# A change to a kernel

A Trainium2 kernel in Tile for eight cores. Each change is traced through the code before it is run; then its result is given, and at the end why.

## The inputs

From the reference program:

~~~python
D_MODEL = 2048
BATCH = 1
SEQ = 1024
DEPTH = 1
N_MIXERS = 4
MIX_WIDTH = D_MODEL
RMS_EPS = 1e-6
NEG_INF = -1e30
S5_GROUP = 16
S5_GROUPS = MIX_WIDTH // S5_GROUP
S5_STATE = 64
S5_DT_MIN = 1e-3
S5_DT_MAX = 1e-1
DIFF_HEADS = 16
DIFF_HEAD_DIM = MIX_WIDTH // (2 * DIFF_HEADS)
Q_BLOCK = 128
MOBA_HEADS = 16
MOBA_HEAD_DIM = MIX_WIDTH // MOBA_HEADS
MOBA_BLOCK = 256
MOBA_TOPK = 3
MOBA_Q_CHUNK = 16
SWA_Q_HEADS = 32
SWA_KV_HEADS = 4
SWA_HEAD_DIM = MIX_WIDTH // SWA_Q_HEADS
SWA_WINDOW = 128
kernel_name = 'hybrid_s5_diff_moba_swa_trunk'
_drawn_inputs = setup_float32
def setup_float32(seed: int = 0) -> dict:
    key = jax.random.key(0)
    ks = jax.random.split(key, 32)
    f32 = jnp.float32
    d, e = D_MODEL, MIX_WIDTH
    n_a, n_b, n_c, n_d = (_n_layers_of(0), _n_layers_of(1), _n_layers_of(2), _n_layers_of(3))
    g, p, c = S5_GROUPS, S5_STATE, S5_GROUP
    def nrm(k, shape, scale):
        return jax.random.normal(k, shape, f32) * scale
    swa_cols = SWA_Q_HEADS * SWA_HEAD_DIM + 2 * SWA_KV_HEADS * SWA_HEAD_DIM + e
    n_idx = jnp.arange(p, dtype=f32)
    return {
        'x': nrm(ks[0], (BATCH, SEQ, d), 1.0),
        'pre_norm': 1.0 + nrm(ks[1], (DEPTH, d), 0.02),
        'post_norm': 1.0 + nrm(ks[2], (DEPTH, d), 0.02),
        's5_w_in': nrm(ks[3], (n_a, d, 2 * e), d ** -0.5),
        's5_a_re': -0.5 + nrm(ks[4], (n_a, g, p), 0.01),
        's5_a_im': math.pi * n_idx + nrm(ks[5], (n_a, g, p), 0.01),
        's5_log_dt': jax.random.uniform(ks[6], (n_a, g), f32, math.log(S5_DT_MIN), math.log(S5_DT_MAX)),
        's5_b_re': nrm(ks[7], (n_a, g, p, c), (2 * c) ** -0.5),
        's5_b_im': nrm(ks[8], (n_a, g, p, c), (2 * c) ** -0.5),
        's5_c_re': nrm(ks[9], (n_a, g, c, p), 0.5),
        's5_c_im': nrm(ks[10], (n_a, g, c, p), 0.5),
        's5_d': nrm(ks[11], (n_a, e), 1.0),
        's5_w_glu': nrm(ks[12], (n_a, e, e), e ** -0.5),
        's5_b_glu': nrm(ks[13], (n_a, e), 0.01),
        's5_w_out': nrm(ks[14], (n_a, e, d), e ** -0.5),
        'diff_w_in': nrm(ks[15], (n_b, d, 4 * e), d ** -0.5),
        'diff_lq1': nrm(ks[16], (n_b, DIFF_HEAD_DIM), 0.1),
        'diff_lk1': nrm(ks[17], (n_b, DIFF_HEAD_DIM), 0.1),
        'diff_lq2': nrm(ks[18], (n_b, DIFF_HEAD_DIM), 0.1),
        'diff_lk2': nrm(ks[19], (n_b, DIFF_HEAD_DIM), 0.1),
        'diff_subln': 1.0 + nrm(ks[20], (n_b, 2 * DIFF_HEAD_DIM), 0.02),
        'diff_w_out': nrm(ks[21], (n_b, e, d), e ** -0.5),
        'moba_w_in': nrm(ks[22], (n_c, d, 4 * e), d ** -0.5),
        'moba_w_out': nrm(ks[23], (n_c, e, d), e ** -0.5),
        'swa_w_in': nrm(ks[24], (n_d, d, swa_cols), d ** -0.5),
        'swa_sinks': nrm(ks[25], (n_d, SWA_Q_HEADS), 0.5),
        'swa_w_out': nrm(ks[26], (n_d, e, d), e ** -0.5),
    }
def setup_float32(seed=0):
    import zlib
    import numpy as np
    out = dict(_drawn_inputs(seed))
    spreads = {}
    factors = {'post_norm': 3.904, 's5_a_re': 8.0, 's5_b_glu': 8.0}
    for name, (base, spread) in spreads.items():
        noise = np.random.default_rng([zlib.crc32(name.encode()), seed]).standard_normal(out[name].shape)
        drawn = base * np.exp(spread * noise) if base else spread * noise
        out[name] = jnp.asarray(drawn.astype(out[name].dtype))
    for name, factor in factors.items():
        out[name] = (out[name] * factor).astype(out[name].dtype)
    return out
def setup_inputs():
    return {k: jnp.asarray(v).astype(jnp.bfloat16) for k, v in setup_float32(0).items()}
~~~

## The kernel

This version passes the check below.

~~~python
import math
import ml_dtypes
import numpy as np
from concourse import bass, mybir
from concourse.libnrt import PhysicalAddress, get_dma_mask_from_physical, logical_to_physical_core_id
AF = mybir.ActivationFunctionType
OP = mybir.AluOpType
BF = mybir.dt.bfloat16
F32 = mybir.dt.float32
CORES = ("core_a", "core_b", "hbm")
GROUPS = [list(range(8))]
P = 128
EPS = 1e-6
MAGIC = 12582912.0
TWO_PI = 6.283185
N_LO = -7
PW = 258
PIECES = (1, 1, 2, 4, 4, 2, 2)
def input_shard_spec():
    return {
        "s5_a_re": (None, CORES, None),
        "s5_a_im": (None, CORES, None),
        "s5_log_dt": (None, CORES),
        "s5_b_re": (None, CORES, None, None),
        "s5_b_im": (None, CORES, None, None),
        "s5_c_re": (None, CORES, None, None),
        "s5_c_im": (None, CORES, None, None),
        "s5_d": (None, CORES),
        "s5_b_glu": (None, CORES),
        "post_norm": (None, CORES),
        "s5_w_glu": (None, None, CORES),
        "s5_w_out": (None, None, CORES),
    }
def _consts():
    i = np.arange(P)
    mask = (i[None, :] // 16 >= i[:, None] // 16).astype(np.float32)
    swap = np.zeros((P, P))
    swap[i, (i + 64) % P] = 1.0
    cb = np.concatenate([np.eye(P), mask, swap, np.ones((P, P))], axis=1).astype(ml_dtypes.bfloat16)
    sg = np.where(i < 64, 1.0, -1.0)[:, None]
    cf = np.concatenate(
        [
            np.tile(np.arange(P), (P, 1)),
            np.tile(np.arange(N_LO, N_LO + 16), (P, 1)),
            sg,
            -sg,
            TWO_PI * sg,
            np.full((P, 1), math.pi / 2),
            np.full((P, 1), EPS),
            np.full((P, 1), -0.5),
        ],
        axis=1,
    ).astype(np.float32)
    return cb, cf
def kernel(tc, ins, outs):
    nc = tc.nc
    with (
        tc.sbuf_pool(name="big", bufs=1) as big,
        tc.sbuf_pool(name="sm", bufs=1) as sm,
        tc.psum_pool(name="psum", bufs=1) as psum,
        tc.manual_schedule(),
    ):
        _body(tc, nc, ins, outs, big, sm, psum)
def _body(tc, nc, ins, outs, big, sm, psum):
    V, S, G, T, SY = nc.vector, nc.scalar, nc.gpsimd, nc.tensor, nc.sync
    def at(off, shape, dt, name):
        return big.tile(shape, dt, name=name, offset=off)
    def K(shape, dt, name, bufs=1):
        return sm.tile(shape, dt, name=name, tag=name, bufs=bufs)
    def ps(tag, bufs=1, dt=F32):
        return psum.tile([P, 512 if dt == F32 else 1024], dt, name=tag, tag=tag, bufs=bufs)
    def tt(out, a, b, op, eng=V):
        eng.tensor_tensor(out=out, in0=a, in1=b, op=op)
    def ts(out, a, s1, o0, s2=None, o1=OP.bypass, eng=V):
        if s2 is None:
            eng.tensor_scalar(out=out, in0=a, scalar1=s1, scalar2=None, op0=o0)
        else:
            eng.tensor_scalar(out=out, in0=a, scalar1=s1, scalar2=s2, op0=o0, op1=o1)
    def bc_in(ap, n):
        return ap.unsqueeze(2).to_broadcast([P, ap.shape[1], n])
    def bc_out(ap, n):
        return ap.unsqueeze(1).to_broadcast([P, n, ap.shape[1]])
    pid = SY.partition_id()
    cb_np, cf_np = _consts()
    cb_d = nc.inline_tensor(cb_np, name="cb")
    cf_d = nc.inline_tensor(cf_np, name="cf")
    w_u = at(0, [P, 16, 256], BF, "w_u")
    w_z = at(8192, [P, 16, 256], BF, "w_z")
    w_g = at(16384, [P, 16, 256], BF, "w_g")
    gT = at(24576, [P, 2, 1024], BF, "gT")
    sz = at(28672, [P, 2, 1024], BF, "sz")
    GA = 32768
    aw = at(GA, [P, 16, 128], F32, "aw")
    ar = at(GA + 8192, [P, 16, 128], F32, "ar")
    prod1 = at(GA + 16384, [P, 16, 128], BF, "prod1")
    prod2 = at(GA + 20480, [P, 16, 128], BF, "prod2")
    BtT = at(GA + 24576, [P, 16, 128], BF, "BtT")
    dD = at(GA + 28672, [P, 16, 128], BF, "dD")
    HA = 65536
    h_all, off = [], HA
    for i, n in enumerate(PIECES):
        w = n * 128 + (2 if i == len(PIECES) - 1 else 0)
        h_all.append(at(off, [P, 8, w], BF, f"h_all{i}"))
        off += 16 * w
    where = [(i, j) for i, n in enumerate(PIECES) for j in range(n)]
    SS = 99328
    x_own = at(SS, [P, 2048], BF, "x_own")
    h_mine = at(SS + 4096, [P, 2050], BF, "h_mine")
    UT = at(SS + 8256, [P, 16, 128], BF, "UT")
    COS = at(SS + 12352, [P, 16, 128], BF, "COS")
    SIN = at(SS + 16448, [P, 16, 128], BF, "SIN")
    ON = at(SS + 20544, [P, 16, 128], BF, "ON")
    O2 = at(SS + 24640, [P, 16, 128], BF, "O2")
    M0 = at(SS + 28736, [P, 16, 128], BF, "M0")
    Bt = at(SS + 32832, [P, 16, 192], BF, "Bt")
    rhoT = at(SS + 38976, [P, 16, 128], F32, "rhoT")
    SW = SS + 47168
    XR = 157056
    xo = XR + 16384
    names = ("wP", "rP", "eP", "sP", "cP", "Pr", "Pi", "BB1", "BB2", "bt1", "bt2")
    wP, rP, eP, sP, cP, Pr, Pi, BB1, BB2, bt1, bt2 = (
        at(xo + 1024 * i, [P, 16, 16], BF if n.startswith("BB") else F32, n) for i, n in enumerate(names)
    )
    BC = at(xo + 11264, [P, 512], BF, "BC")
    C1 = at(xo + 12288, [P, 16, 16], BF, "C1")
    C2 = at(xo + 12800, [P, 16, 16], BF, "C2")
    Er = at(XR, [P, 16, 15, 16], BF, "Er")
    Ei = at(XR + 7680, [P, 16, 15, 16], BF, "Ei")
    CC = at(xo + 14336, [P, 2, 128], BF, "CC")
    cb = K([P, 512], BF, "cb")
    cf = K([P, 150], F32, "cf")
    ident, mask, swap, ones = (cb[:, 128 * j : 128 * j + 128] for j in range(4))
    kio, nvec = cf[:, 0:128], cf[:, 128:144]
    sg, nsg, tpisg, halfpi, epsc, mhalf = (cf[:, 144 + j : 145 + j] for j in range(6))
    prmr = K([16, 5, 128], BF, "prmr")
    prm = K([P, 80], F32, "prm")
    dtb = K([P, 16], BF, "dtb")
    gain_o = K([P, 256], BF, "gain_o")
    zero = K([P, 512], BF, "zero")
    V.memset(zero[:], 0.0)
    S.dma_start(out=cb[:], in_=cb_d[:])
    S.dma_start(out=prmr[:, 2], in_=ins["pre_norm"][0].rearrange("(k p) -> k p", p=P))
    S.dma_start(
        out=prmr[:, 0].rearrange("g (h p) -> g h p", h=2),
        in_=ins["s5_a_re"][0].unsqueeze(1).to_broadcast([16, 2, 64]),
    )
    S.dma_start(
        out=prmr[:, 1].rearrange("g (h p) -> g h p", h=2),
        in_=ins["s5_a_im"][0].unsqueeze(1).to_broadcast([16, 2, 64]),
    )
    S.dma_start(out=dtb[:], in_=ins["s5_log_dt"][0:1, :].to_broadcast([P, 16]))
    G.dma_start(
        out=prmr[:, 3].rearrange("g (t c) -> g t c", t=8),
        in_=ins["s5_d"][0].rearrange("(g c) -> g c", c=16).unsqueeze(1).to_broadcast([16, 8, 16]),
    )
    G.dma_start(out=prmr[0:2, 4], in_=ins["s5_b_glu"][0].rearrange("(h p) -> h p", p=P))
    G.dma_start(out=cf[:], in_=cf_d[:])
    xk = ins["x"][0].rearrange("(k t) d -> k t d", t=8)
    for lo, hi in ((0, 512), (512, 1024), (1024, 2048)):
        SY.dma_start(
            out=x_own[:, lo:hi], in_=xk[:, bass.ds(pid, 1), lo:hi].rearrange("k o d -> k (o d)")
        )
    wiv = ins["s5_w_in"][0].rearrange("(k p) n -> p k n", p=P)
    def load_u(q):
        SY.dma_start(out=w_u[:, 4 * q : 4 * q + 4], in_=wiv[:, 4 * q : 4 * q + 4, bass.ds(pid * 256, 256)])
    def load_b():
        for lo, nm in ((0, "s5_b_re"), (64, "s5_b_im")):
            SY.dma_start(
                out=BC[lo : lo + 64, 0:256].rearrange("p (g c) -> p g c", g=16), in_=ins[nm][0].rearrange("g p c -> p g c")
            )
    def load_c():
        for lo, nm in ((0, "s5_c_re"), (64, "s5_c_im")):
            SY.dma_start(out=CC[:, :, lo : lo + 64], in_=ins[nm][0].rearrange("(h g) c p -> (g c) h p", h=2))
    load_u(0)
    def small(name, n=16):
        return K([P, n], F32, name)
    rho, v8, rA = small("rho"), small("v8"), small("rA", 8)
    lrdt, lrc, v, vr, tmp, mag1 = (small(n) for n in ("lrdt", "lrc", "v", "vr", "tmp", "mag1"))
    den, f1, f2, rden = (small(n) for n in ("den", "f1", "f2", "rden"))
    def prep_exponents():
        tt(lrdt[:], lr, dt[:], OP.mult)
        tt(v[:], li, dt[:], OP.mult)
        ts(lrc[:], lrdt[:], -10.0, OP.max)
        ts(v[:], v[:], 1.0 / (2 * math.pi), OP.mult)
        tt(eP[:], bc_in(lrc[:], 16), bc_out(nvec, 16), OP.mult)
        S.activation(eP[:], eP[:], AF.Exp)
        S.activation(mag1[:], lrdt[:], AF.Exp)
        S.activation(rho[:], lrc[:], AF.Exp, scale=8.0)
        ts(tmp[:], v[:], MAGIC, OP.add, MAGIC, OP.subtract)
        tt(den[:], lr, lr, OP.mult)
        tt(vr[:], v[:], tmp[:], OP.subtract)
        tt(f1[:], li, li, OP.mult)
        tt(wP[:], bc_in(vr[:], 16), bc_out(nvec, 16), OP.mult)
        ts(v8[:], vr[:], 8.0, OP.mult)
        ts(rP[:], wP[:], MAGIC, OP.add, MAGIC, OP.subtract)
        ts(tmp[:], v8[:], MAGIC, OP.add, MAGIC, OP.subtract)
        tt(rP[:], wP[:], rP[:], OP.subtract)
        S.activation(sP[:], rP[:], AF.Sin, scale=TWO_PI)
        S.activation(cP[:], rP[:], AF.Abs)
        S.activation(cP[:], cP[:], AF.Sin, scale=-TWO_PI, bias=halfpi)
        tt(v8[:], v8[:], tmp[:], OP.subtract)
        tt(den[:], den[:], f1[:], OP.add)
        ts(bglh[:], prm[:, 64:66], 0.5, OP.mult)
    def prep_powers():
        tt(aw[:], bc_in(v8[:], 128), bc_out(kio, 16), OP.mult, G)
        ts(ar[:], aw[:], MAGIC, OP.add, MAGIC, OP.subtract, G)
        tt(ar[:], aw[:], ar[:], OP.subtract, G)
        tt(dD[:], bc_out(ident, 16), bc_in(dcol, 128), OP.mult, G)
        G.tensor_copy(rhoT[:], bc_in(rho[:], 128))
        G.memset(rhoT[:, :, 127:128], 0.0)
        V.reciprocal(rden[:], den[:])
        tt(Pr[:], eP[:], cP[:], OP.mult)
        tt(Pi[:], eP[:], sP[:], OP.mult)
        for lo, hi in ((-N_LO, 8 - N_LO), (0, -N_LO)):
            for src, dst in ((Pr, Er), (Pi, Ei)):
                S.activation(dst[:, :, lo:hi], src[:, :, lo:hi].unsqueeze(3).to_broadcast([P, 16, hi - lo, 16]), AF.Copy)
        S.activation(aw[:], ar[:], AF.Abs)
        abr, abi, fr, fi, f3, f4 = (small(n) for n in ("abr", "abi", "fr", "fi", "f3", "f4"))
        tt(abr[:], mag1[:], cP[:, :, 1 - N_LO], OP.mult)
        tt(abi[:], mag1[:], sP[:, :, 1 - N_LO], OP.mult)
        ts(abr[:], abr[:], -1.0, OP.add)
        tt(f2[:], abi[:], li, OP.mult)
        tt(f1[:], abr[:], lr, OP.mult)
        tt(f3[:], abi[:], lr, OP.mult)
        tt(f4[:], abr[:], li, OP.mult)
        tt(fr[:], f1[:], f2[:], OP.add)
        tt(fi[:], f3[:], f4[:], OP.subtract)
        tt(fr[:], fr[:], rden[:], OP.mult)
        tt(fi[:], fi[:], rden[:], OP.mult)
        nsfr, nsfi, nfi = (small(n) for n in ("nsfr", "nsfi", "nfi"))
        ts(nsfr[:], fr[:], nsg, OP.mult)
        ts(nsfi[:], fi[:], nsg, OP.mult)
        ts(nfi[:], fi[:], -1.0, OP.mult)
        return fr, nsfr, nsfi, nfi
    def prep_c():
        pt = ps("tr", 2, BF)
        for hh in range(2):
            T.transpose(pt[:, 128 * hh : 128 * hh + 128], CC[:, hh, :], ident)
        V.tensor_copy(BC[:, 256:512], pt[:, 0:256])
    def prep_bb(fr, nsfr, nsfi, nfi):
        pt = ps("sc", 2)
        T.matmul(pt[:], lhsT=swap, rhs=BC[:], start=True, stop=True)
        g3 = lambda a: a.rearrange("p (g c) -> p g c", g=16)
        B1, B2 = g3(BC[:, 0:256]), g3(pt[:, 0:256])
        tt(bt1[:], bc_in(fr[:], 16), B1, OP.mult)
        tt(bt2[:], bc_in(nsfi[:], 16), B2, OP.mult)
        tt(BB1[:], bt1[:], bt2[:], OP.add)
        tt(bt1[:], bc_in(nfi[:], 16), B1, OP.mult)
        tt(bt2[:], bc_in(nsfr[:], 16), B2, OP.mult)
        tt(BB2[:], bt1[:], bt2[:], OP.add)
        ts(C1[:], g3(BC[:, 256:512]), sg, OP.mult)
        ts(C2[:], g3(pt[:, 256:512]), -1.0, OP.mult)
    def table(out, c1, c2, n0, step):
        i0 = n0 - N_LO
        sl = slice(i0, i0 + 8) if step > 0 else slice(i0, i0 - 8 if i0 - 8 >= 0 else None, -1)
        v4 = [p_[:].rearrange("p g (t c) -> p g t c", t=8) for p_ in (prod1, prod2)]
        for o_, e_, c_ in ((v4[0], Er, c1), (v4[1], Ei, c2)):
            tt(o_, e_[:, :, sl], c_[:].unsqueeze(2).to_broadcast([P, 16, 8, 16]), OP.mult)
        tt(out[:], prod1[:], prod2[:], OP.add)
    def prep_bt():
        for q in range(2):
            pt = ps("tr", 2, BF)
            for j in range(8):
                T.transpose(pt[:, 128 * j : 128 * j + 128], BtT[:, 8 * q + j], ident)
            ptv = pt[:].rearrange("p (g s) -> p g s", g=8)
            S.activation(Bt[:, 8 * q : 8 * q + 8, 64:192], ptv, AF.Copy)
            S.activation(Bt[:, 8 * q : 8 * q + 8, 0:64], ptv[:, :, 64:128], AF.Copy)
    def prep_rot():
        S.activation(COS[:], aw[:], AF.Sin, scale=-TWO_PI, bias=halfpi)
    def prep_rot2():
        S.activation(SIN[:], ar[:], AF.Sin, scale=tpisg)
    warm = ps("sc", 2)
    for _ in range(9):
        T.matmul(warm[:], lhsT=zero[:, 0:128], rhs=zero[:], start=True, stop=True)
    jk = K([P, 1], F32, "jk")
    S.activation(jk[:], zero[:, 0:1], AF.Exp)
    pp = ps("sc", 2, BF)
    for j, n in ((2, 16), (0, 16), (1, 16), (3, 16), (4, 2)):
        T.transpose(pp[:, 16 * j : 16 * j + n], prmr[0:n, j], ident[0:n, 0:n])
    V.tensor_copy(prm[:, 0:66], pp[:, 0:66])
    lr, li, gain_f, dcol = (prm[:, 16 * j : 16 * j + 16] for j in range(4))
    ssq = K([P, 2], F32, "ssq")
    ms = K([P, 1], F32, "ms")
    rst = K([P, 1], F32, "rst")
    dt = K([P, 16], F32, "dt")
    S.activation(dt[:], dtb[:], AF.Exp)
    bglh = K([P, 2], F32, "bglh")
    xt = {}
    for first, n, tag in ((0, 1, "acc0"), (1, 1, "acc1"), (2, 2, "acc2"), (4, 4, "acc3"), (8, 4, "tr"), (12, 4, "tr")):
        xt[first] = ps(tag, 2 if tag == "tr" else 1, BF)
        for j in range(n):
            T.transpose(
                xt[first][:, 128 * j : 128 * j + 128], x_own[:, 128 * (first + j) : 128 * (first + j) + 128], ident
            )
    def h_act(first, n):
        for j in range(n):
            k = first + j
            S.activation(
                h_mine[:, 128 * k : 128 * k + 128], xt[first][:, 128 * j : 128 * j + 128], AF.Copy,
                scale=gain_f[:, k : k + 1],
            )
    def h_dve(first, n):
        V.tensor_tensor(
            out=h_mine[:, 128 * first : 128 * (first + n)].rearrange("p (k c) -> p k c", k=n),
            in0=xt[first][:, 0 : 128 * n].rearrange("p (k c) -> p k c", k=n),
            in1=bc_in(gain_f[:, first : first + n], 128), op=OP.mult,
        )
    with tc.collective(replica_groups=GROUPS, shared_outs=[h[:] for h in h_all], sems=len(PIECES)) as cc:
        def send_h(i):
            k = sum(PIECES[:i])
            last = i == len(PIECES) - 1
            cc.remote_dma_broadcast_einops(
                h_all[i][:], h_mine[:, 128 * k : 128 * (k + PIECES[i]) + (2 if last else 0)],
                remote_sem=cc.sems[i], repeat="R p f -> S p R f",
            )
        h_act(0, 1)
        send_h(0)
        h_dve(1, 1)
        send_h(1)
        h_dve(2, 2)
        send_h(2)
        G.memset(CC[:, 0, 0:1], 0.0)
        G.memset(w_u[:, 4, 0:1], 0.0)
        load_c()
        load_u(1)
        h_act(4, 4)
        send_h(3)
        G.memset(BC[:, 0:1], 0.0)
        G.memset(w_u[:, 8, 0:1], 0.0)
        load_b()
        load_u(2)
        h_dve(8, 4)
        send_h(4)
        G.memset(w_u[:, 12, 0:1], 0.0)
        load_u(3)
        S.activation(gT[:, 0], x_own[:, 0:1024], AF.Square, accum_out=ssq[:, 0:1])
        h_act(12, 4)
        send_h(5)
        prep_exponents()
        V.tensor_tensor_reduce(
            out=gT[:, 1], in0=x_own[:, 1024:2048], in1=x_own[:, 1024:2048], scale=1.0,
            scalar=0.0, op0=OP.mult, op1=OP.add, accum_out=ssq[:, 1:2],
        )
        tt(ms[:], ssq[:, 0:1], ssq[:, 1:2], OP.add)
        ts(ms[:], ms[:], 1.0 / 2048, OP.mult, EPS, OP.add)
        G.tensor_tensor(out=rst[:], in0=ms[:], in1=mhalf, op=OP.pow)
        V.tensor_copy(h_mine[:, 2048:2049], rst[:])
        tt(h_mine[:, 2049:2050], rst[:], h_mine[:, 2048:2049], OP.subtract)
        send_h(6)
        G.memset(w_z[:, 0, 0:1], 0.0)
        for i in range(len(PIECES)):
            cc.wait_inc(cc.sems[i], 16, acquire=[h_all[i][:]])
    for q in range(2):
        SY.dma_start(
            out=w_z[:, 8 * q : 8 * q + 8], in_=wiv[:, 8 * q : 8 * q + 8, bass.ds(pid * 256 + 2048, 256)]
        )
    wgv = ins["s5_w_glu"][0].rearrange("(k p) n -> p k n", p=P)
    for q in range(2):
        SY.dma_start(out=w_g[:, 8 * q : 8 * q + 8], in_=wgv[:, 8 * q : 8 * q + 8])
    SY.dma_start(out=gain_o[:], in_=ins["post_norm"][0:1, :].to_broadcast([P, 256]))
    up = [ps(f"acc{i}") for i in range(4)]
    hooks = {}
    fs = []
    hooks[1] = lambda: (fs.extend(prep_powers()), prep_c())
    hooks[5] = lambda: (prep_bb(*fs), table(BtT, BB1, BB2, 7, -1), table(ON, C1, C2, -7, 1))
    hooks[12] = lambda: (prep_bt(), prep_rot())
    for k in range(16):
        i, j = where[k]
        for t in range(8):
            T.matmul(
                up[t // 2][:, 256 * (t % 2) : 256 * (t % 2) + 256],
                lhsT=h_all[i][:, t, 128 * j : 128 * j + 128],
                rhs=w_u[:, k], start=(k == 0 and t % 2 == 0), stop=(k == 15),
                skip_group_check=True,
            )
        if k in hooks:
            hooks[k]()
    w_o = at(0, [P, 16, 256], BF, "w_o")
    wov = ins["s5_w_out"][0].rearrange("(k p) n -> p k n", p=P)
    for q in range(2):
        SY.dma_start(out=w_o[:, 8 * q : 8 * q + 8], in_=wov[:, 8 * q : 8 * q + 8])
    xres = [None] * 8
    def load_x(t):
        xres[t] = at(XR + 4096 * t, [P, 2048], BF, f"xres{t}")
        SY.dma_start(out=xres[t][:], in_=xk[:, t])
    for t in range(4):
        load_x(t)
    pz = []
    def zmm():
        for i in range(4):
            ct, th = i // 2, i % 2
            pz.append(ps(f"acc{i}"))
            for k in range(16):
                pi_, j = where[k]
                T.matmul(
                    pz[i][:], lhsT=w_z[:, k, 128 * ct : 128 * ct + 128],
                    rhs=h_all[pi_][:, 4 * th : 4 * th + 4, 128 * j : 128 * j + 128],
                    start=(k == 0), stop=(k == 15),
                )
                yield
    zg = zmm()
    def zf(n):
        for _ in range(n):
            next(zg, None)
    Ub = at(SS, [P, 16, 8, 16], BF, "Ub")
    hl = h_all[-1]
    HR = 128 * PIECES[-1]
    tt(rA[:], hl[:, :, HR], hl[:, :, HR + 1], OP.add)
    for t in range(8):
        src = up[t // 2][:, 256 * (t % 2) : 256 * (t % 2) + 256].rearrange("p (g c) -> p g c", g=16)
        if t in (2, 3, 7):
            S.activation(Ub[:, :, t], src, AF.Copy, scale=rA[:, t : t + 1])
        else:
            ts(Ub[:, :, t], src, rA[:, t : t + 1], OP.mult)
    prep_rot2()
    dR = at(SS + 4096, [P, 8, 128], BF, "dR")
    tt(dR[:], bc_out(ident, 8), bc_in(hl[:, :, HR], 128), OP.mult, G)
    r_bc = K([P, 1024], BF, "r_bc")
    def v3(a):
        return a.rearrange("p (g c) -> p g c", g=4)
    SA, SB, Qs, V1, V2 = (
        [at(SW + 1056 * (2 * i + b), [P, 514], BF, f"{n}{b}") for b in range(2)]
        for i, n in enumerate(("SA", "SB", "Qs", "V1", "V2"))
    )
    for b in range(2):
        V.memset(Qs[b][:, 0:1], 0.0)
    pys = {}
    def ut(q):
        pt = ps("tr", 2, BF)
        for j in range(8):
            T.transpose(pt[:, 128 * j : 128 * j + 128], Ub[:, 8 * q + j].rearrange("p t c -> p (t c)"), ident)
        V.tensor_copy(UT[:, 8 * q : 8 * q + 8], pt[:].rearrange("p (g c) -> p g c", g=8))
    def o2_mm(q):
        pt = ps(f"acc{2 + q % 2}")
        T.matmul(pt[:], lhsT=swap, rhs=ON[:, 4 * q : 4 * q + 4], start=True, stop=True)
        S.activation(O2[:, 4 * q : 4 * q + 4], v3(pt[:]), AF.Copy)
    def s_mm(q):
        for dst, lo in ((SA, 64), (SB, 0)):
            pa = ps("sc", 2)
            for j in range(4):
                g = 4 * q + j
                T.matmul(
                    pa[:, 128 * j : 128 * j + 128], lhsT=Bt[:, g, lo : lo + 128], rhs=UT[:, g], start=True, stop=True
                )
            S.activation(dst[q % 2][:, 0:512], pa[:], AF.Copy)
    def m0_mm(q):
        gs = slice(4 * q, 4 * q + 4)
        pt = ps(f"acc{2 + q % 2}")
        T.matmul(pt[:], lhsT=ident, rhs=dD[:, gs], start=True, stop=False, skip_group_check=True)
        for j in range(4):
            T.matmul(
                pt[:, 128 * j : 128 * j + 128], lhsT=BtT[:, 4 * q + j], rhs=ON[:, 4 * q + j],
                start=False, stop=(j == 3), skip_group_check=True,
            )
        tt(M0[:, gs], v3(pt[:]), bc_out(mask, 4), OP.mult)
    def chain(q):
        gs = slice(4 * q, 4 * q + 4)
        b = q % 2
        t1, t2, qs = SA[b], SB[b], Qs[b]
        tt(v3(t1[:, 0:512]), v3(t1[:, 0:512]), COS[:, gs], OP.mult)
        tt(v3(t2[:, 0:512]), v3(t2[:, 0:512]), SIN[:, gs], OP.mult)
        tt(t1[:, 0:512], t1[:, 0:512], t2[:, 0:512], OP.add)
        V.tensor_tensor_scan(
            out=qs[:, 1:513], data0=t1[:, 0:512], data1=rhoT[:, gs].rearrange("p g c -> p (g c)"),
            initial=0.0, op0=OP.add, op1=OP.mult,
        )
        tt(v3(V1[b][:, 0:512]), v3(qs[:, 0:512]), COS[:, gs], OP.mult)
        tt(v3(V2[b][:, 0:512]), v3(qs[:, 0:512]), SIN[:, gs], OP.mult)
    def y_mm(q):
        b = q % 2
        py = ps("tr", 2)
        for j in range(4):
            g = 4 * q + j
            o = py[:, 128 * j : 128 * j + 128]
            T.matmul(o, lhsT=UT[:, g], rhs=M0[:, g], start=True, stop=False)
            T.matmul(o, lhsT=V1[b][:, 128 * j : 128 * j + 128], rhs=ON[:, g], start=False, stop=False)
            T.matmul(o, lhsT=V2[b][:, 128 * j : 128 * j + 128], rhs=O2[:, g], start=False, stop=True)
        S.activation(
            Yb[:, :, 64 * q : 64 * q + 64].rearrange("p t (g c) -> p g t c", g=4),
            py[:].rearrange("p (g t c) -> p g t c", g=4, t=8),
            AF.Gelu_apprx_tanh,
        )
    def gt_mm(cc, hf):
        pt = ps("tr", 2, BF)
        for t in range(8):
            T.transpose(pt[:, 128 * t : 128 * t + 128], Yb[:, t, 128 * hf : 128 * hf + 128], ident)
        V.tensor_copy(gT[:, hf, 0:512], pt[:, 0:512])
        S.activation(gT[:, hf, 512:1024], pt[:, 512:1024], AF.Copy)
        for th in range(2):
            cc.remote_dma_broadcast_einops(
                g_all[:, hf, th], gT[:, hf, 512 * th : 512 * th + 512],
                remote_sem=cc.sems[2 * hf + th], repeat="R p f -> S p R f",
            )
    zr, tz = {}, {}
    UTO = SS + 8256
    def z_scale(i):
        zr[i] = at(SS + 1024 * i, [P, 512], BF, f"zr{i}")
        tt(zr[i][:], pz[i][:], r_bc[:, 512 * (i % 2) : 512 * (i % 2) + 512], OP.mult)
    def z_tanh(i):
        tz[i] = at(UTO + 1024 * i, [P, 512], BF, f"tz{i}")
        S.activation(tz[i][:], zr[i][:], AF.Tanh, scale=0.5)
    def z_gate(i):
        ct, th = i // 2, i % 2
        s_ = sz[:, ct, 512 * th : 512 * th + 512]
        V.scalar_tensor_tensor(out=s_, in0=tz[i][:], scalar=1.0, in1=zr[i][:], op0=OP.add, op1=OP.mult)
        tt(s_, s_, gT[:, ct, 512 * th : 512 * th + 512], OP.mult)
    zf(6)
    m0_mm(0)
    ut(0)
    zf(2)
    m0_mm(1)
    s_mm(0)
    for q in range(4):
        o2_mm(q)
    S.activation(jk[:], zero[:, 0:1], AF.Gelu_apprx_tanh)
    chain(0)
    ut(1)
    s_mm(1)
    m0_mm(2)
    chain(1)
    for th in range(2):
        pt = ps(f"acc{2 + th}")
        T.matmul(pt[:], lhsT=ones, rhs=dR[:, 4 * th : 4 * th + 4], start=True, stop=True)
        S.activation(r_bc[:, 512 * th : 512 * th + 512], pt[:], AF.Copy)
    m0_mm(3)
    zf(4)
    Yb = at(SS + 4096, [P, 8, 256], BF, "Yb")
    y_mm(0)
    g_all = at(GA, [P, 2, 2, 8, 512], BF, "g_all")
    with tc.collective(replica_groups=GROUPS, shared_outs=[g_all[:]], sems=4) as cc:
        zf(4)
        s_mm(2)
        chain(2)
        zf(6)
        y_mm(1)
        zf(4)
        s_mm(3)
        gt_mm(cc, 0)
        chain(3)
        z_scale(0)
        zf(6)
        y_mm(2)
        zf(9)
        y_mm(3)
        S.activation(jk[:], zero[:, 0:1], AF.Tanh)
        zf(3)
        gt_mm(cc, 1)
        zf(64)
        for i in range(4):
            cc.wait_inc(cc.sems[i], 16, acquire=[g_all[:, i // 2, i % 2]])
    for i in range(1, 4):
        z_scale(i)
    for i in range(4):
        z_tanh(i)
    for i in range(4):
        z_gate(i)
    for t in range(4, 8):
        load_x(t)
    o_all = at(SS, [P, 8, 8, PW], BF, "o_all")
    G.memset(o_all[:].rearrange("p t r c -> p (t r c)").bitcast(F32), 0.0)
    y2_all = at(HA, [P, 4, 8, 2, 256], BF, "y2_all")
    y2 = at(8192, [P, 4, 2, 256], BF, "y2")
    tgs = [at(12288 + 1024 * b, [P, 2, 256], BF, f"tg{b}") for b in range(2)]
    with tc.collective(replica_groups=GROUPS, shared_outs=[y2_all[:]], sems=4) as cc:
        pg = [ps(f"acc{i}") for i in range(4)]
        def gate_mm(hf, qt):
            for ct in range(2):
                for r in range(8):
                    T.matmul(
                        pg[qt][:, 256 * ct : 256 * ct + 256],
                        lhsT=w_g[:, 2 * r + hf, 128 * ct : 128 * ct + 128],
                        rhs=g_all[:, hf, qt // 2, r, 256 * (qt % 2) : 256 * (qt % 2) + 256],
                        start=(hf == 0 and r == 0 and ct == 0), stop=(hf == 1 and r == 7),
                        skip_group_check=True,
                    )
        for qt in range(4):
            gate_mm(0, qt)
        for qt in range(4):
            gate_mm(1, qt)
            tg = tgs[qt % 2]
            for ct in range(2):
                S.activation(
                    tg[:, ct], pg[qt][:, 256 * ct : 256 * ct + 256], AF.Tanh, scale=0.5, bias=bglh[:, ct : ct + 1]
                )
            V.scalar_tensor_tensor(
                out=y2[:, qt], in0=tg[:], scalar=1.0, in1=sz[:, :, 256 * qt : 256 * qt + 256],
                op0=OP.add, op1=OP.mult,
            )
            cc.remote_dma_broadcast_einops(
                y2_all[:, qt], y2[:, qt], remote_sem=cc.sems[qt], repeat="R p h f -> S p R h f"
            )
        for qt in range(4):
            cc.wait_inc(cc.sems[qt], 16, acquire=[y2_all[:, qt]])
    piece = at(SS + 33024, [P, 8, PW], BF, "piece")
    fins = [at(SS + 37152 + 4096 * b, [P, 2048], BF, f"fin{b}") for b in range(3)]
    fts = [at(SS + 49440 + 2560 * b, [P, 1280], BF, f"ft{b}") for b in range(2)]
    sqs = [at(14336 + 512 * b, [P, 256], BF, f"sq{b}") for b in range(2)]
    sqf = small("sqf", 8)
    ov = outs[0][0].rearrange("(k t) d -> k t d", t=8)
    def out_mm(t):
        po = ps("sc", 2)
        for r in range(8):
            for ct in range(2):
                T.matmul(
                    po[:, 0:256],
                    lhsT=y2_all[:, t // 2, r, ct, 128 * (t % 2) : 128 * (t % 2) + 128],
                    rhs=w_o[:, 2 * r + ct],
                    start=(r == 0 and ct == 0), stop=(r == 7 and ct == 1),
                )
        S.activation(sqs[t % 2][:], po[:, 0:256], AF.Square, scale=0.25, accum_out=sqf[:, t : t + 1])
        V.scalar_tensor_tensor(
            out=piece[:, t, 0:256], in0=po[:, 0:256], scalar=0.25, in1=gain_o[:], op0=OP.mult, op1=OP.mult
        )
        S.activation(piece[:, t, 256:257], sqf[:, t : t + 1], AF.Copy)
        tt(piece[:, t, 257:258], sqf[:, t : t + 1], piece[:, t, 256:257], OP.subtract)
    def send(cc, t):
        for arm in tc.SwitchCoreId([mybir.EngineType.Pool], n=256):
            me = arm.logical % 8
            node = arm.node_id_4
            chip = arm.logical - me
            phys = [logical_to_physical_core_id(chip + r, node, trn_type="TRN2") for r in range(8)]
            to = PhysicalAddress.from_phys(phys[0], node_id=node)
            masks = [get_dma_mask_from_physical(ph, phys[0]) for ph in phys]
            cc.remote_dma(
                o_all[:, t, me], piece[:, t], remote_sem=cc.sems[t], pid=to.pnc, routing_id=to.rid,
                dma_engine_mask=masks[me],
            )
            if me == 0:
                cc.wait_inc(cc.sems[t], sum(m.bit_count() for m in masks), acquire=[o_all[:, t]])
    rss = {}
    def row_scale(t):
        ss, rss[t] = K([P, 1], F32, "ss", 2), K([P, 1], F32, "rs", 2)
        V.tensor_reduce(out=ss[:], in_=o_all[:, t, :, 256:258], axis=mybir.AxisListType.XY, op=OP.add)
        ts(ss[:], ss[:], 1.0 / 2048, OP.mult, EPS, OP.add)
        tt(rss[t][:], ss[:], mhalf, OP.pow, G)
    def combine(t, nv, ns, npool, cuts=1):
        f = fins[t % 3][:].rearrange("p (r c) -> p r c", r=8)
        xr = xres[t][:].rearrange("p (r c) -> p r c", r=8)
        w = 8 // cuts
        for c in range(cuts):
            r0 = w * c
            fv = fts[(t + c) % 2][:, 0 : 256 * (w - nv)].rearrange("p (r c) -> p r c", r=w - nv)
            a, b, e = r0 + nv, r0 + w - npool, r0 + w
            S.activation(fv, o_all[:, t, a:e, 0:256], AF.Copy, scale=rss[t][:])
            V.scalar_tensor_tensor(
                out=f[:, r0:a], in0=o_all[:, t, r0:a, 0:256], scalar=rss[t][:], in1=xr[:, r0:a],
                op0=OP.mult, op1=OP.add,
            )
            if npool:
                tt(f[:, b:e], fv[:, b - a : e - a], xr[:, b:e], OP.add, G)
            tt(f[:, a:b], fv[:, 0 : b - a], xr[:, a:b], OP.add)
            SY.dma_start(out=ov[:, t, 256 * r0 : 256 * e], in_=fins[t % 3][:, 256 * r0 : 256 * e])
    with tc.collective(replica_groups=GROUPS, shared_outs=[o_all[:]], sems=8) as cc:
        for t in range(8):
            out_mm(t)
            send(cc, t)
            if t >= 2:
                combine(t - 2, 3, 5, 2)
            if t >= 1:
                row_scale(t - 1)
        combine(6, 3, 5, 2)
        row_scale(7)
        combine(7, 2, 2, 0, cuts=2)
~~~

## The check

Each version is built for the chip and then run in the instruction-level simulator with its race detector on. The run must end, and the outputs must be finite and agree with the reference within bounds. A version can fail by a data race, a semaphore race, a deadlock, NaN or inf, wrong values, a read of memory that it has not written, or a refusal by the build. The simulator fills memory that was never written with NaN and refuses most reads of bytes that still belong to an earlier tile. Tile gives a tile its slot at its first write; tiles of one tag take their slots in the order in which the code first writes them, while other ready work may be reordered; a deadlock over slots is found when the kernel is built. The race detector takes semaphore waits and drains, with what follows from them, as order. Queue order serves between TensorE's matmuls and transposes, except in the row-tile case below; on another engine it does not order a compute instruction's write after an earlier compute instruction's read, whatever the distance. It also counts as data races, when nothing orders them, two engines on one PSUM bank and 32-partition quadrant, reads included; two matmuls from different row tiles of one tiling mode into one bank and quadrant; and two Pool instructions in which different Q7 cores both read or both write the same 16 partitions, the cores being counted from each operand's start partition. A wait on an engine's compute instruction covers its earlier compute instructions. Most reads of SBUF or PSUM bytes last written under another tensor's name are refused, padding included.

## Change 1, to the kernel above

~~~diff
--- before.py
+++ after.py
@@ -15,7 +15,7 @@
 TWO_PI = 6.283185
 N_LO = -7
 PW = 258
-PIECES = (1, 1, 2, 4, 4, 2, 2)
+PIECES = (1, 1, 2, 2, 2, 4, 2, 2)
 def input_shard_spec():
     return {
         "s5_a_re": (None, CORES, None),
@@ -172,6 +172,7 @@
         for lo, nm in ((0, "s5_c_re"), (64, "s5_c_im")):
             SY.dma_start(out=CC[:, :, lo : lo + 64], in_=ins[nm][0].rearrange("(h g) c p -> (g c) h p", h=2))
     load_u(0)
+    load_u(1)
     def small(name, n=16):
         return K([P, n], F32, name)
     rho, v8, rA = small("rho"), small("v8"), small("rA", 8)
@@ -202,19 +203,16 @@
         tt(den[:], den[:], f1[:], OP.add)
         ts(bglh[:], prm[:, 64:66], 0.5, OP.mult)
     def prep_powers():
-        tt(aw[:], bc_in(v8[:], 128), bc_out(kio, 16), OP.mult, G)
-        ts(ar[:], aw[:], MAGIC, OP.add, MAGIC, OP.subtract, G)
+        ts(ar[:], aw[:], MAGIC, OP.add, MAGIC, OP.subtract)
         tt(ar[:], aw[:], ar[:], OP.subtract, G)
         tt(dD[:], bc_out(ident, 16), bc_in(dcol, 128), OP.mult, G)
         G.tensor_copy(rhoT[:], bc_in(rho[:], 128))
         G.memset(rhoT[:, :, 127:128], 0.0)
-        V.reciprocal(rden[:], den[:])
-        tt(Pr[:], eP[:], cP[:], OP.mult)
-        tt(Pi[:], eP[:], sP[:], OP.mult)
         for lo, hi in ((-N_LO, 8 - N_LO), (0, -N_LO)):
             for src, dst in ((Pr, Er), (Pi, Ei)):
                 S.activation(dst[:, :, lo:hi], src[:, :, lo:hi].unsqueeze(3).to_broadcast([P, 16, hi - lo, 16]), AF.Copy)
         S.activation(aw[:], ar[:], AF.Abs)
+        S.activation(COS[:], aw[:], AF.Sin, scale=-TWO_PI, bias=halfpi)
         abr, abi, fr, fi, f3, f4 = (small(n) for n in ("abr", "abi", "fr", "fi", "f3", "f4"))
         tt(abr[:], mag1[:], cP[:, :, 1 - N_LO], OP.mult)
         tt(abi[:], mag1[:], sP[:, :, 1 - N_LO], OP.mult)
@@ -265,8 +263,6 @@
             ptv = pt[:].rearrange("p (g s) -> p g s", g=8)
             S.activation(Bt[:, 8 * q : 8 * q + 8, 64:192], ptv, AF.Copy)
             S.activation(Bt[:, 8 * q : 8 * q + 8, 0:64], ptv[:, :, 64:128], AF.Copy)
-    def prep_rot():
-        S.activation(COS[:], aw[:], AF.Sin, scale=-TWO_PI, bias=halfpi)
     def prep_rot2():
         S.activation(SIN[:], ar[:], AF.Sin, scale=tpisg)
     warm = ps("sc", 2)
@@ -319,24 +315,24 @@
         send_h(1)
         h_dve(2, 2)
         send_h(2)
-        G.memset(CC[:, 0, 0:1], 0.0)
-        G.memset(w_u[:, 4, 0:1], 0.0)
-        load_c()
-        load_u(1)
         h_act(4, 4)
         send_h(3)
+        send_h(4)
+        G.memset(CC[:, 0, 0:1], 0.0)
         G.memset(BC[:, 0:1], 0.0)
         G.memset(w_u[:, 8, 0:1], 0.0)
+        load_c()
+        load_u(2)
         load_b()
-        load_u(2)
         h_dve(8, 4)
-        send_h(4)
+        send_h(5)
         G.memset(w_u[:, 12, 0:1], 0.0)
         load_u(3)
         S.activation(gT[:, 0], x_own[:, 0:1024], AF.Square, accum_out=ssq[:, 0:1])
         h_act(12, 4)
-        send_h(5)
+        send_h(6)
         prep_exponents()
+        tt(aw[:], bc_in(v8[:], 128), bc_out(kio, 16), OP.mult, G)
         V.tensor_tensor_reduce(
             out=gT[:, 1], in0=x_own[:, 1024:2048], in1=x_own[:, 1024:2048], scale=1.0,
             scalar=0.0, op0=OP.mult, op1=OP.add, accum_out=ssq[:, 1:2],
@@ -344,9 +340,12 @@
         tt(ms[:], ssq[:, 0:1], ssq[:, 1:2], OP.add)
         ts(ms[:], ms[:], 1.0 / 2048, OP.mult, EPS, OP.add)
         G.tensor_tensor(out=rst[:], in0=ms[:], in1=mhalf, op=OP.pow)
+        V.reciprocal(rden[:], den[:])
+        tt(Pr[:], eP[:], cP[:], OP.mult)
+        tt(Pi[:], eP[:], sP[:], OP.mult)
         V.tensor_copy(h_mine[:, 2048:2049], rst[:])
         tt(h_mine[:, 2049:2050], rst[:], h_mine[:, 2048:2049], OP.subtract)
-        send_h(6)
+        send_h(7)
         G.memset(w_z[:, 0, 0:1], 0.0)
         for i in range(len(PIECES)):
             cc.wait_inc(cc.sems[i], 16, acquire=[h_all[i][:]])
@@ -361,9 +360,10 @@
     up = [ps(f"acc{i}") for i in range(4)]
     hooks = {}
     fs = []
-    hooks[1] = lambda: (fs.extend(prep_powers()), prep_c())
-    hooks[5] = lambda: (prep_bb(*fs), table(BtT, BB1, BB2, 7, -1), table(ON, C1, C2, -7, 1))
-    hooks[12] = lambda: (prep_bt(), prep_rot())
+    hooks[1] = lambda: fs.extend(prep_powers())
+    hooks[5] = prep_c
+    hooks[7] = lambda: (prep_bb(*fs), table(BtT, BB1, BB2, 7, -1), table(ON, C1, C2, -7, 1))
+    hooks[14] = prep_bt
     for k in range(16):
         i, j = where[k]
         for t in range(8):
@@ -413,7 +413,7 @@
         else:
             ts(Ub[:, :, t], src, rA[:, t : t + 1], OP.mult)
     prep_rot2()
-    dR = at(SS + 4096, [P, 8, 128], BF, "dR")
+    dR = K([P, 8, 128], BF, "dR")
     tt(dR[:], bc_out(ident, 8), bc_in(hl[:, :, HR], 128), OP.mult, G)
     r_bc = K([P, 1024], BF, "r_bc")
     def v3(a):
@@ -492,12 +492,11 @@
                 remote_sem=cc.sems[2 * hf + th], repeat="R p f -> S p R f",
             )
     zr, tz = {}, {}
-    UTO = SS + 8256
     def z_scale(i):
-        zr[i] = at(SS + 1024 * i, [P, 512], BF, f"zr{i}")
+        zr[i] = at(SS + 38976 + 1024 * i, [P, 512], BF, f"zr{i}")
         tt(zr[i][:], pz[i][:], r_bc[:, 512 * (i % 2) : 512 * (i % 2) + 512], OP.mult)
     def z_tanh(i):
-        tz[i] = at(UTO + 1024 * i, [P, 512], BF, f"tz{i}")
+        tz[i] = at(SS + 43072 + 1024 * i, [P, 512], BF, f"tz{i}")
         S.activation(tz[i][:], zr[i][:], AF.Tanh, scale=0.5)
     def z_gate(i):
         ct, th = i // 2, i % 2
@@ -508,38 +507,37 @@
     m0_mm(0)
     ut(0)
     zf(2)
+    s_mm(0)
+    ut(1)
     m0_mm(1)
-    s_mm(0)
+    zf(2)
+    s_mm(1)
     for q in range(4):
         o2_mm(q)
     S.activation(jk[:], zero[:, 0:1], AF.Gelu_apprx_tanh)
     chain(0)
-    ut(1)
-    s_mm(1)
-    m0_mm(2)
-    chain(1)
-    for th in range(2):
-        pt = ps(f"acc{2 + th}")
-        T.matmul(pt[:], lhsT=ones, rhs=dR[:, 4 * th : 4 * th + 4], start=True, stop=True)
-        S.activation(r_bc[:, 512 * th : 512 * th + 512], pt[:], AF.Copy)
-    m0_mm(3)
     zf(4)
     Yb = at(SS + 4096, [P, 8, 256], BF, "Yb")
     y_mm(0)
+    chain(1)
+    s_mm(2)
+    m0_mm(2)
+    zf(8)
+    y_mm(1)
     g_all = at(GA, [P, 2, 2, 8, 512], BF, "g_all")
     with tc.collective(replica_groups=GROUPS, shared_outs=[g_all[:]], sems=4) as cc:
-        zf(4)
-        s_mm(2)
         chain(2)
-        zf(6)
-        y_mm(1)
-        zf(4)
+        m0_mm(3)
         s_mm(3)
+        for th in range(2):
+            pt = ps(f"acc{2 + th}")
+            T.matmul(pt[:], lhsT=ones, rhs=dR[:, 4 * th : 4 * th + 4], start=True, stop=True)
+            S.activation(r_bc[:, 512 * th : 512 * th + 512], pt[:], AF.Copy)
         gt_mm(cc, 0)
         chain(3)
+        zf(4)
+        y_mm(2)
         z_scale(0)
-        zf(6)
-        y_mm(2)
         zf(9)
         y_mm(3)
         S.activation(jk[:], zero[:, 0:1], AF.Tanh)
@@ -548,6 +546,8 @@
         zf(64)
         for i in range(4):
             cc.wait_inc(cc.sems[i], 16, acquire=[g_all[:, i // 2, i % 2]])
+    o_all = at(SS, [P, 8, 8, PW], BF, "o_all")
+    G.memset(o_all[:].rearrange("p t r c -> p (t r c)").bitcast(F32), 0.0)
     for i in range(1, 4):
         z_scale(i)
     for i in range(4):
@@ -556,12 +556,16 @@
         z_gate(i)
     for t in range(4, 8):
         load_x(t)
-    o_all = at(SS, [P, 8, 8, PW], BF, "o_all")
-    G.memset(o_all[:].rearrange("p t r c -> p (t r c)").bitcast(F32), 0.0)
+    piece = at(SS + 33024, [P, 8, PW], BF, "piece")
+    fins = [at(SS + 37152 + 4096 * b, [P, 2048], BF, f"fin{b}") for b in range(3)]
+    fts = [at(SS + 49440 + 2560 * b, [P, 1280], BF, f"ft{b}") for b in range(2)]
+    sqs = [at(14336 + 512 * b, [P, 256], BF, f"sq{b}") for b in range(2)]
+    sqf = small("sqf", 8)
+    ov = outs[0][0].rearrange("(k t) d -> k t d", t=8)
     y2_all = at(HA, [P, 4, 8, 2, 256], BF, "y2_all")
     y2 = at(8192, [P, 4, 2, 256], BF, "y2")
     tgs = [at(12288 + 1024 * b, [P, 2, 256], BF, f"tg{b}") for b in range(2)]
-    with tc.collective(replica_groups=GROUPS, shared_outs=[y2_all[:]], sems=4) as cc:
+    with tc.collective(replica_groups=GROUPS, shared_outs=[y2_all[:], o_all[:]], sems=12) as cc:
         pg = [ps(f"acc{i}") for i in range(4)]
         def gate_mm(hf, qt):
             for ct in range(2):
@@ -591,73 +595,73 @@
             )
         for qt in range(4):
             cc.wait_inc(cc.sems[qt], 16, acquire=[y2_all[:, qt]])
-    piece = at(SS + 33024, [P, 8, PW], BF, "piece")
-    fins = [at(SS + 37152 + 4096 * b, [P, 2048], BF, f"fin{b}") for b in range(3)]
-    fts = [at(SS + 49440 + 2560 * b, [P, 1280], BF, f"ft{b}") for b in range(2)]
-    sqs = [at(14336 + 512 * b, [P, 256], BF, f"sq{b}") for b in range(2)]
-    sqf = small("sqf", 8)
-    ov = outs[0][0].rearrange("(k t) d -> k t d", t=8)
-    def out_mm(t):
-        po = ps("sc", 2)
-        for r in range(8):
-            for ct in range(2):
-                T.matmul(
-                    po[:, 0:256],
-                    lhsT=y2_all[:, t // 2, r, ct, 128 * (t % 2) : 128 * (t % 2) + 128],
-                    rhs=w_o[:, 2 * r + ct],
-                    start=(r == 0 and ct == 0), stop=(r == 7 and ct == 1),
+        def out_mm(t):
+            po = ps("sc", 2)
+            for r in range(8):
+                for ct in range(2):
+                    T.matmul(
+                        po[:, 0:256],
+                        lhsT=y2_all[:, t // 2, r, ct, 128 * (t % 2) : 128 * (t % 2) + 128],
+                        rhs=w_o[:, 2 * r + ct],
+                        start=(r == 0 and ct == 0), stop=(r == 7 and ct == 1),
+                    )
+            S.activation(sqs[t % 2][:], po[:, 0:256], AF.Square, scale=0.25, accum_out=sqf[:, t : t + 1])
+            V.scalar_tensor_tensor(
+                out=piece[:, t, 0:256], in0=po[:, 0:256], scalar=0.25, in1=gain_o[:], op0=OP.mult, op1=OP.mult
+            )
+            S.activation(piece[:, t, 256:257], sqf[:, t : t + 1], AF.Copy)
+            tt(piece[:, t, 257:258], sqf[:, t : t + 1], piece[:, t, 256:257], OP.subtract)
+        def send(cc, t):
+            for arm in tc.SwitchCoreId([mybir.EngineType.Pool], n=256):
+                me = arm.logical % 8
+                node = arm.node_id_4
+                chip = arm.logical - me
+                phys = [logical_to_physical_core_id(chip + r, node, trn_type="TRN2") for r in range(8)]
+                to = PhysicalAddress.from_phys(phys[0], node_id=node)
+                masks = [get_dma_mask_from_physical(ph, phys[0]) for ph in phys]
+                cc.remote_dma(
+                    o_all[:, t, me], piece[:, t], remote_sem=cc.sems[4 + t], pid=to.pnc, routing_id=to.rid,
+                    dma_engine_mask=masks[me],
                 )
-        S.activation(sqs[t % 2][:], po[:, 0:256], AF.Square, scale=0.25, accum_out=sqf[:, t : t + 1])
-        V.scalar_tensor_tensor(
-            out=piece[:, t, 0:256], in0=po[:, 0:256], scalar=0.25, in1=gain_o[:], op0=OP.mult, op1=OP.mult
-        )
-        S.activation(piece[:, t, 256:257], sqf[:, t : t + 1], AF.Copy)
-        tt(piece[:, t, 257:258], sqf[:, t : t + 1], piece[:, t, 256:257], OP.subtract)
-    def send(cc, t):
-        for arm in tc.SwitchCoreId([mybir.EngineType.Pool], n=256):
-            me = arm.logical % 8
-            node = arm.node_id_4
-            chip = arm.logical - me
-            phys = [logical_to_physical_core_id(chip + r, node, trn_type="TRN2") for r in range(8)]
-            to = PhysicalAddress.from_phys(phys[0], node_id=node)
-            masks = [get_dma_mask_from_physical(ph, phys[0]) for ph in phys]
-            cc.remote_dma(
-                o_all[:, t, me], piece[:, t], remote_sem=cc.sems[t], pid=to.pnc, routing_id=to.rid,
-                dma_engine_mask=masks[me],
-            )
-            if me == 0:
-                cc.wait_inc(cc.sems[t], sum(m.bit_count() for m in masks), acquire=[o_all[:, t]])
-    rss = {}
-    def row_scale(t):
-        ss, rss[t] = K([P, 1], F32, "ss", 2), K([P, 1], F32, "rs", 2)
-        V.tensor_reduce(out=ss[:], in_=o_all[:, t, :, 256:258], axis=mybir.AxisListType.XY, op=OP.add)
-        ts(ss[:], ss[:], 1.0 / 2048, OP.mult, EPS, OP.add)
-        tt(rss[t][:], ss[:], mhalf, OP.pow, G)
-    def combine(t, nv, ns, npool, cuts=1):
-        f = fins[t % 3][:].rearrange("p (r c) -> p r c", r=8)
-        xr = xres[t][:].rearrange("p (r c) -> p r c", r=8)
-        w = 8 // cuts
-        for c in range(cuts):
-            r0 = w * c
-            fv = fts[(t + c) % 2][:, 0 : 256 * (w - nv)].rearrange("p (r c) -> p r c", r=w - nv)
-            a, b, e = r0 + nv, r0 + w - npool, r0 + w
-            S.activation(fv, o_all[:, t, a:e, 0:256], AF.Copy, scale=rss[t][:])
+                if me == 0:
+                    cc.wait_inc(cc.sems[4 + t], sum(m.bit_count() for m in masks), acquire=[o_all[:, t]])
+        rss, fvs = {}, {}
+        def row_scale(t):
+            ss, rss[t] = K([P, 1], F32, "ss", 2), K([P, 1], F32, "rs", 2)
+            V.tensor_reduce(out=ss[:], in_=o_all[:, t, :, 256:258], axis=mybir.AxisListType.XY, op=OP.add)
+            ts(ss[:], ss[:], 1.0 / 2048, OP.mult, EPS, OP.add)
+            tt(rss[t][:], ss[:], mhalf, OP.pow, G)
+        def views(t):
+            f = fins[t % 3][:].rearrange("p (r c) -> p r c", r=8)
+            return f, xres[t][:].rearrange("p (r c) -> p r c", r=8)
+        def scaled(t, r0, a, e):
+            f, xr = views(t)
+            n = e - a
+            fvs[t, r0] = fts[(t + (r0 > 0)) % 2][:, 0 : 256 * n].rearrange("p (r c) -> p r c", r=n)
+            S.activation(fvs[t, r0], o_all[:, t, a:e, 0:256], AF.Copy, scale=rss[t][:])
             V.scalar_tensor_tensor(
                 out=f[:, r0:a], in0=o_all[:, t, r0:a, 0:256], scalar=rss[t][:], in1=xr[:, r0:a],
                 op0=OP.mult, op1=OP.add,
             )
-            if npool:
+        def finish(t, r0, a, b, e):
+            f, xr = views(t)
+            fv = fvs[t, r0]
+            if e > b:
                 tt(f[:, b:e], fv[:, b - a : e - a], xr[:, b:e], OP.add, G)
             tt(f[:, a:b], fv[:, 0 : b - a], xr[:, a:b], OP.add)
             SY.dma_start(out=ov[:, t, 256 * r0 : 256 * e], in_=fins[t % 3][:, 256 * r0 : 256 * e])
-    with tc.collective(replica_groups=GROUPS, shared_outs=[o_all[:]], sems=8) as cc:
         for t in range(8):
             out_mm(t)
             send(cc, t)
             if t >= 2:
-                combine(t - 2, 3, 5, 2)
+                scaled(t - 2, 0, 3, 8)
             if t >= 1:
                 row_scale(t - 1)
-        combine(6, 3, 5, 2)
+            if t >= 2:
+                finish(t - 2, 0, 3, 6, 8)
+        scaled(6, 0, 4, 8)
         row_scale(7)
-        combine(7, 2, 2, 0, cuts=2)
+        finish(6, 0, 4, 8, 8)
+        for r0 in (0, 4):
+            scaled(7, r0, r0 + 2, r0 + 4)
+            finish(7, r0, r0 + 2, r0 + 4, r0 + 4)
~~~

### Trace

1. The diff, in order.
 - `PIECES` goes from 7 to 8 entries, changing the `h_all` tiles, `cc.sems` and `send_h`.
 - `load_u(1)` moves up.
 - In `prep_powers`, `aw` leaves, `ar` rounding moves to V, `rden/Pr/Pi` leave and COS enters; `prep_rot` goes.
 - The first collective is reordered: load gating memsets, sends 3 to 7, `aw` on Pool, `rden/Pr/Pi` on V.
 - Hooks become 1, 5, 7, 14.
 - `dR` moves to pool `sm`. `zr`/`tz` move to SS+38976 and SS+43072.
 - The mixer order changes: `m0_mm(3)`, `s_mm(3)` and the `r_bc` matmuls now lie inside the `g_all` collective.
 - `o_all` and its memset move ahead of the gates; the last two collectives merge with `sems=12`.
 - `combine` is split into `scaled` and `finish`.

2. `PIECES`: the sum is 1+1+2+2+2+4+2+2 = 16, with starts 0,1,2,4,6,8,12,14. `h_act(4,4)` writes columns 512..1023; `send_h(3)` takes 512..767 and `send_h(4)` 768..1023. `h_dve(8,4)` precedes `send_h(5)` (1024..1535). `h_act(12,4)` precedes `send_h(6)` (1536..1791), and `send_h(7)` takes 1792..2049, which includes the two rst columns written just before it. The total width stays 2050, so `h_all` ends at 65536+32800 = 98336, below SS = 99328. The wait loop covers eight semaphores. `HR` = 256 still points at the rst columns. This agrees throughout.

3. Loads: does every load still land before its reader? `w_u` quarters 0 and 1 come early, 2 and 3 after their gating memsets. The one-column memsets on CC, BC and `w_u` precede `load_c`, `load_b` and `load_u`, which overwrite those bytes under the same tile name. `BC[:, 0:256]` is loaded in both partition halves, and `BC[:, 256:512]` is written by `prep_c` at hook 5, before `prep_bb` reads it at hook 7. Closed.

4. Prep order. `aw` is written on Pool from `v8` after `prep_exponents` finishes `v8`. At hook 1 V writes `ar` from `aw`, Pool subtracts, S takes Abs into `aw`, then COS reads `aw`; SIN later reads `ar`. `Pr`, `Pi`, `rden` have their sources `eP,cP,sP,den` from `prep_exponents`. The V form `MAGIC add, MAGIC subtract` in fp32 is the one already used on `v` and `wP`; the Trainium skill's VectorE page gives FP32 compute inside the engine, so the rounding stands. `table` (hook 7) writes BtT before `prep_bt` (hook 14), and `Bt` is first read by `s_mm(0)`. No read lacks its writer.

5. `dR` in `sm` adds 2048 bytes. The fixed tiles end at 157056+32768 = 189824. `sm` holds about 1024+600+1280+320+512+1024+2048 plus small tiles, near 9 KiB, then 2 KiB more: about 201,000. The Trainium skill's SBUF page puts the usable size near 208 KiB, 212,992 bytes. There is room.

6. Mixer counts. `zf` totals 6, 8, 10, 14, 22 before the `g_all` collective, then 26 at `z_scale(0)`, so `pz[0]` (16 steps) is complete. `pz[1]` takes acc1 at step 17, `pz[2]` takes acc2 at step 33, inside `zf(9)` (27..35), and `pz[3]` takes acc3 at 49. The last other users of acc2/acc3 are `m0_mm(2)`, `m0_mm(3)` and the two `r_bc` matmuls, all earlier. Each of these is evacuated by its own copy. No tag cycle.

7. Double buffers. `s_mm(2)` rewrites `SA[0]`/`SB[0]` after `chain(0)`; `chain(2)` rewrites `V1[0]`/`V2[0]` after `y_mm(0)`; `s_mm(3)` follows `chain(1)`; `chain(3)` follows `y_mm(1)`. `ut(1)` precedes `s_mm(2)`, and each `m0_mm(q)` precedes `y_mm(q)`. `gt_mm(cc, 0)` reads Yb columns 0..127, written by `y_mm(0)` and `y_mm(1)`. Of the earlier tiles, Yb overlaps only `h_mine`, whose last reader is `send_h(7)`. Sound.

8. `g_all` spans GA..GA+32768, covering BtT (GA+24576) and `dD` (GA+28672). `m0_mm(3)` now reads both after the collective opens. Can a peer write `g_all` under those reads, or can the claim lock up? A tile's release depends on all its accessors, `m0_mm(3)` among them, so a claim of `g_all`, at entry or at the first send, waits for those TensorE reads. Does `m0_mm(3)` wait on anything behind that claim? It needs acc3, freed by `m0_mm(1)`'s V read and `o2_mm(3)`'s copy, plus ON, BtT and `dD`, long written. `chain(2)` before it uses only V, with SA/SB filled by S. No Pool work stands between: the last Pool writer needed is earlier. Peers wait for the ready signal, and each core reaches `m0_mm(3)` without a peer's `g_all` data. From the printed lines there is no cycle, provided the claim sits on a queue that this work does not use. How the collective issues it is not printed.

9. `zr`/`tz` lie on `rhoT` (SS+38976..47168). `rhoT`'s last reader is `chain(3)`, and `z_scale(0)` comes after it. `r_bc` is written before `z_scale(0)`. Good.

10. `o_all` covers SS..SS+33024. Earlier occupants are `x_own`, `h_mine`, Ub, Yb, UT, COS, SIN, ON, O2, M0 and 192 bytes of Bt; all finish by `y_mm(3)` and `gt_mm(cc, 1)`. `zr`/`tz` no longer lie there, so the earlier memset harms nothing. `piece` (to SS+37152) and `fins` (to SS+49440) overlap Bt, `rhoT`, `zr`, `tz` and part of SA..V2; their first writes come in `out_mm` and `scaled`, after `z_gate`.

11. The merged collective uses sems 0..3 for `y2_all` and 4..11 for `o_all`. `send` uses `cc.sems[4 + t]` in both the DMA and the wait, so counts do not mix. `o_all` is zeroed before entry, so no peer's write precedes the memset. `y2_all` is read in `out_mm` after its four acquires.

12. `scaled`/`finish`: in iteration t, `scaled(t-2,0,3,8)` reads `rss[t-2]`, then `row_scale(t-1)` takes the other "rs" slot, whose holder `rss[t-3]` was last read in `scaled(t-3)`. First trip t=2: fts[0], n=5, 1280 elements, an exact fit. Tail: `scaled(6,0,4,8)` has n=4, `finish` has b=e=8, so Pool is skipped and V adds rows 4..7. For t=7, r0=0 uses fts[1] and r0=4 uses fts[0], after `finish(6)` read it. Rows 0..7 are all written and stored. Only core 0 waits on its Pool, and its peers send without waiting on it after entry.

13. The riskiest new access is `m0_mm(3)`'s read of BtT and `dD` inside the `g_all` collective; it closes on the release of those tiles coming after all accessors, with no dependence back on the claim. The remaining doubt is a slot deadlock there. The forecast is a pass.

Verdict before the run: it passes the check (chance of passing: 72 in 100).

### Result

The version passed the check.

## Why change 1 passed

A near version deadlocked:

~~~text
concourse.bass_interp.DeadlockException: Deadlock detected!
Tile Yb_652 (needed by I-666, InstActivation from kernel.py::478) is waiting for a slot of tag 'offset=103424 bytes=4096 bufs=1 align_bytes=32' of pool 'big' (bufs=1); live tiles on the bytes of that tag's free slots: dR_545.
Tile sc_731 (needed by I-732, InstMatmult from kernel.py::442) is waiting for a slot of tag 'sc' (without tag= or offset=, a tile's tag is its name) of pool 'psum' (bufs=2); all of that tag's slots are held by sc_673, sc_679.
If the tiles on a line above must be live at the same time, raise bufs= for their tag or give some of them another tag.
[cut]
~~~

From that version to this one:

~~~diff
--- before.py
+++ after.py
@@ -414,5 +414,5 @@
             ts(Ub[:, :, t], src, rA[:, t : t + 1], OP.mult)
     prep_rot2()
-    dR = at(SS + 4096, [P, 8, 128], BF, "dR")
+    dR = K([P, 8, 128], BF, "dR")
     tt(dR[:], bc_out(ident, 8), bc_in(hl[:, :, HR], 128), OP.mult, G)
     r_bc = K([P, 1024], BF, "r_bc")
~~~

The break could most easily have come at `Yb`. The change moves the two `ones` by `dR` matmuls that fill `r_bc` behind `y_mm(0)`, `y_mm(1)`, `m0_mm(3)` and `s_mm(3)`, whereas the old kernel ran them before `Yb` existed. `Yb` is `at(SS + 4096, ...)`, byte 99328+4096 = 103424.

In the near version `dR` sat at that same offset. The message shows `Yb_652`, needed by an activation (likely the Gelu of `y_mm(0)`), waiting on the live `dR_545`. A second line shows `sc_731`, likely the first tile of `s_mm(3)`, waiting while `sc_673` and `sc_679`, likely those of `s_mm(2)`, hold both slots.

The cycle follows, likely in this form. The copies that free those two run on the scalar queue behind the blocked Gelu. `s_mm(3)` therefore cannot start, the `dR` matmuls stand behind it on TensorE, and `dR` is never released. The deciding rule, that a tile gets its bytes only when the earlier tile on them is released, comes from the stated check and the message.

`dR = K([P, 8, 128], BF, "dR")` gives `dR` its own bytes. `Yb` then waits only for `h_mine`, last read by `send_h(7)`, so its first write needs nothing later in the program.

On a chip. No chip run of this version is shown, and a pass in the simulator leaves that open.

The trace in hindsight. The forecast was right. Step 7 decided it, with "Yb overlaps only `h_mine`", but it never set this against the late reads of `dR`; step 5 treated that move as space only, and step 13 named `m0_mm(3)` as the riskiest access.

Step 1 is false that "`s_mm(3)`" "now" lies inside the `g_all` collective: it stood there before.

Step 10's "part of SA..V2" is loose but true: `fins` end at SS+49440, inside SB0, so they cover SA0, SA1 and the start of SB0.

Step 6 is inexact in "evacuated by its own copy": the `m0_mm` tiles are read out by the V multiply with `mask`, and only the `r_bc` tiles by a copy.

Step 12 is false in "Only core 0 waits on its Pool": the default `cc.wait_inc` holds no engine, and later accesses of `o_all` wait for the count.

Step 8 rested on the unprinted issue of the collective; the pass settles that doubt for the build and simulator.

To carry over. When a reordering moves the last read of a tile at a fixed offset past the first write of another tile on the same bytes, check whether that read can still be reached in each engine's order, or whether one of the two was given other bytes.
